# A change to a kernel

A Trainium2 kernel in raw Bass. Each change is traced through the code before it is run; then its result is given, and at the end why.

## The inputs

From the reference program:

~~~python
D_MODEL = 2048
BATCH = 1
SEQ = 1024
DEPTH = 1
CHUNK = 64
EPS = 1e-6
S5_WIDTH = D_MODEL // 2
S5_GROUP = 16
S5_GROUPS = S5_WIDTH // S5_GROUP
S5_STATE = 64
S5_DT_MIN = 1e-3
S5_DT_MAX = 1e-1
RET_HEADS = 8
RET_WIDTH = D_MODEL // 2
RET_V_HEAD = RET_WIDTH // RET_HEADS
RET_QK_HEAD = RET_V_HEAD // 2
RET_QK = RET_HEADS * RET_QK_HEAD
ROPE_BASE = 10000.0
COL_SIZES = (S5_WIDTH, S5_WIDTH, RET_QK, RET_QK, RET_WIDTH, RET_WIDTH, D_MODEL, D_MODEL)
IN_COLS = 2 * S5_WIDTH + 2 * RET_QK + 2 * RET_WIDTH + 2 * D_MODEL
SPLIT_IDX = (S5_WIDTH,
             2 * S5_WIDTH,
             2 * S5_WIDTH + RET_QK,
             2 * S5_WIDTH + 2 * RET_QK,
             2 * S5_WIDTH + 2 * RET_QK + RET_WIDTH,
             2 * S5_WIDTH + 2 * RET_QK + 2 * RET_WIDTH,
             2 * S5_WIDTH + 2 * RET_QK + 2 * RET_WIDTH + D_MODEL)
kernel_name = "hybrid_s5_retention_gated_block"
_drawn_inputs = setup_inputs
def setup_inputs(seed: int = 0) -> dict:
    key = jax.random.key(seed)
    ks = jax.random.split(key, 20)
    f32 = jnp.float32
    nrm = lambda k, s: jax.random.normal(k, s, f32)
    x = nrm(ks[0], (BATCH, SEQ, D_MODEL))
    norm_pre = 1.0 + 0.01 * nrm(ks[1], (DEPTH, D_MODEL))
    w_in = nrm(ks[2], (DEPTH, D_MODEL, IN_COLS)) * D_MODEL ** -0.5
    lam_re = -0.5 + 0.01 * nrm(ks[3], (DEPTH, S5_GROUPS, S5_STATE))
    lam_im = (math.pi * jnp.arange(S5_STATE, dtype=f32))[None, None, :] + 0.01 * nrm(ks[4], (DEPTH, S5_GROUPS, S5_STATE))
    log_step = jax.random.uniform(ks[5], (DEPTH, S5_GROUPS), f32, math.log(S5_DT_MIN), math.log(S5_DT_MAX))
    s5_b_re = nrm(ks[6], (DEPTH, S5_GROUPS, S5_STATE, S5_GROUP)) * (2 * S5_GROUP) ** -0.5
    s5_b_im = nrm(ks[7], (DEPTH, S5_GROUPS, S5_STATE, S5_GROUP)) * (2 * S5_GROUP) ** -0.5
    s5_c_re = nrm(ks[8], (DEPTH, S5_GROUPS, S5_GROUP, S5_STATE)) * (2 * S5_STATE) ** -0.5
    s5_c_im = nrm(ks[9], (DEPTH, S5_GROUPS, S5_GROUP, S5_STATE)) * (2 * S5_STATE) ** -0.5
    s5_d = nrm(ks[10], (DEPTH, S5_WIDTH))
    w_glu = nrm(ks[11], (DEPTH, S5_WIDTH, S5_WIDTH)) * S5_WIDTH ** -0.5
    b_glu = 0.01 * nrm(ks[12], (DEPTH, S5_WIDTH))
    w_proj_s5 = nrm(ks[13], (DEPTH, S5_WIDTH, D_MODEL)) * S5_WIDTH ** -0.5
    w_proj_ret = nrm(ks[14], (DEPTH, RET_WIDTH, D_MODEL)) * RET_WIDTH ** -0.5
    w_out = nrm(ks[15], (DEPTH, D_MODEL, D_MODEL)) * D_MODEL ** -0.5
    norm_post = 1.0 + 0.01 * nrm(ks[16], (DEPTH, D_MODEL))
    return {"x": x, "norm_pre": norm_pre, "w_in": w_in, "lam_re": lam_re, "lam_im": lam_im,
            "log_step": log_step, "s5_b_re": s5_b_re, "s5_b_im": s5_b_im, "s5_c_re": s5_c_re,
            "s5_c_im": s5_c_im, "s5_d": s5_d, "w_glu": w_glu, "b_glu": b_glu,
            "w_proj_s5": w_proj_s5, "w_proj_ret": w_proj_ret, "w_out": w_out, "norm_post": norm_post}
def setup_inputs(seed=0):
    import zlib
    import numpy as np
    out = dict(_drawn_inputs(seed))
    spreads = {}
    factors = {'norm_pre': 10.707,
     'lam_re': 64.0,
     'lam_im': 17.397,
     'log_step': 18.164,
     's5_b_re': 34.561,
     's5_b_im': 33.483,
     's5_c_re': 34.828,
     's5_c_im': 35.524,
     'b_glu': 28.37,
     'norm_post': 46.858}
    for name, (base, spread) in spreads.items():
        noise = np.random.default_rng([zlib.crc32(name.encode()), seed]).standard_normal(out[name].shape)
        drawn = base * np.exp(spread * noise) if base else spread * noise
        out[name] = __import__('jax').numpy.asarray(drawn.astype(out[name].dtype))
    for name, factor in factors.items():
        out[name] = (out[name] * factor).astype(out[name].dtype)
    return out
~~~

## The kernel

This version passes the check below. Parts that the changes do not touch are left out, as marked.

~~~python
import math
from contextlib import ExitStack
import numpy as np
import concourse.bass as bass
from concourse import mybir
F32 = mybir.dt.float32
F32R = mybir.dt.float32r
I32 = mybir.dt.int32
ALU = mybir.AluOpType
ACT = mybir.ActivationFunctionType
AX_X = mybir.AxisListType.X
P = 128
D_MODEL = 2048
SEQ = 1024
# ... lines 15 to 17 left out
GROUP = 16
GROUPS = S5_WIDTH // GROUP
HEADS = 8
V_HEAD = S5_WIDTH // HEADS
QK_HEAD = V_HEAD // 2
ROPE_BASE = 10000.0
HALF = SEQ // 2
COLS = 512
STEP = 8
CHUNKS = SEQ // STEP
HC = CHUNKS // 2
BLOCK = 128
BLOCKS = SEQ // BLOCK
LEAD = GROUP * (STEP - 1)
# ... lines 32 to 34 left out
TILES = (8, 8, 8, 8, 8, 8, 8, 4, 8, 8, 4, 4, 4, 4, 8, 8)
BASE = tuple(7 * sum(TILES[:g]) for g in range(len(TILES) + 1))
# ... lines 37 to 39 left out
GU, GV, GZR, GZS, GGS0, GQK, GGS1, GGLU, GGR0, GGR1, GWS0, GWS1, GWR0, GWR1, GO0, GO1 = range(16)
ROWS_OUT = (GV, GO0, GO1)
ORDER = tuple((0, 5, 1, 2, 3, 4, 6) if g == GU else tuple(range(7)) for g in range(len(TILES)))
OP_BASE = {GU: 0, GO0: 56, GGLU: 112, GWS0: 140, GWR0: 168}
A21_RET = 196
OPS = 200
# ... lines 46 to 49 left out
KEEP = {3: 2, 4: 1, 5: 0, 6: 3}
# ... lines 51 to 53 left out
COL_OF = (0, 1, 1, 0)
# ... lines 55 to 58 left out
def step_of(g, p, k):
    return BASE[g] + ORDER[g].index(p) * TILES[g] + k
def ended(s):
    if not 0 <= s < STEPS:
        return None
    g, p, k = place(s)
    return (g, p) if k == TILES[g] - 1 else None
# ... lines 66 to 72 left out
    order = {S1: 0, S2: 1, S4: 2, S3: 3}[p]
# ... lines 74 to 81 left out
    order = {1: 0, 2: 1, 4: 2, 6: 3}
# ... lines 83 to 85 left out
def bz_before(g):
    return sum(t // 4 for t in TILES[:g]) + (g > GU)
# ... lines 88 to 94 stand in the diff
    return dve_before(g) + dve_takes(g).index(p) + 1
def bx_count(g, k):
# ... lines 97 to 99 left out
GATE_STEP = {BASE[GWS0 + n // 4] + GATE_AT[GWS0 + n // 4][n % 4]: n for n in range(16)}
ADD_STEP = {BASE[GWS0 + n // 4] + ADD_AT[GWS0 + n // 4][n % 4]: n for n in range(16)}
def loads_until(g, k):
# ... lines 103 to 109 stand in the diff
        def sem(name):
            return ctx.enter_context(nc.semaphore(name))
        bx = sb("bx", [P, 8, COLS])
        by = sb("by", [P, 8, COLS])
# ... lines 114 to 120 left out
        work = sb("work", [P, 23200])
        eye_sb = sb("eye_sb", [P, P])
        ones_sb = sb("ones_sb", [P, P])
# ... lines 124 to 132 left out
        rstd_out = sb("rstd_out", [P, 8])
# ... lines 134 to 139 left out
        def area(a, n):
            return work[:, a:a + n]
# ... lines 142 to 146 left out
        pow_re = area(21568, 576).rearrange("p (j g) -> p j g", j=9)
        pow_im = area(22144, 576).rearrange("p (j g) -> p j g", j=9)
# ... lines 149 to 157 stand in the diff
        lags = area(10240, 2048).rearrange("p (j r m) -> p j r m", j=8, r=2)
        b_ring = area(12288, 2048).rearrange("p (s g c n) -> p s g c n", s=2, g=8, c=2)
# ... lines 160 to 200 left out
        o_row = area(0, 16384).rearrange("p (i n) -> p i n", i=8)
        gain_row = area(16384, 2048)
        x_ring = area(18432, 4096).rearrange("p (s n) -> p s n", s=2)
        x_sum_rows = {0: x_ring[:, 0, :], 1: x_ring[:, 1, :], 4: by[:, 0:4, :].rearrange("p k m -> p (k m)"),
# ... lines 205 to 218 left out
        std_ready, rstd_ready = sem("std_ready"), sem("rstd_ready")
# ... lines 220 to 226 left out
        step_done = sem("step_done")
        act_evac, dve_evac, half_evac = sem("act_evac"), sem("dve_evac"), sem("half_evac")
# ... lines 229 to 232 left out
        rates_ready, rates_full, rates_copied, rates_stored = [sem(f"rates_{w}") for w in ("ready", "full", "copied", "stored")]
        factors_loaded = [sem(f"factors_loaded{n}") for n in range(2)]
        m2_ready, m2_stored = sem("m2_ready"), [sem(f"m2_stored{n}") for n in range(4)]
# ... lines 236 to 264 left out
        out_squared, gained = sem("out_squared"), sem("gained")
        rows_normed, out_std = sem("rows_normed"), sem("out_std")
        rows_loaded = [sem(f"rows_loaded{n}") for n in range(2)]
        late_loaded = sem("late_loaded")
        rows_ready, out_stored = sem("rows_ready"), sem("out_stored")
        bank_done, row_scaled, row_added = sem("bank_done"), sem("row_scaled"), sem("row_added")
        block = ctx.enter_context(nc.Block())
        def half_row(n):
            return slice(D_MODEL // 2 * n, D_MODEL // 2 * (n + 1))
        def kept(b):
            return keep[:, b, :]
        def kept_4(b):
            return keep[:, b, :].rearrange("p (n m) -> p n m", n=4)
# ... lines 278 to 300 left out
        def main_banks(g):
            a = 4 * (g % 2)
            return psum[:, a:a + 4, :]
        def side_banks(g):
            a = 4 - 4 * (g % 2)
            return psum[:, a:a + 4, :]
# ... lines 307 to 327 left out
        def op_block(first, n=4):
# ... lines 329 to 334 left out
        def _(sp):
# ... lines 336 to 426 left out
            def load_mats(n):
# ... lines 428 to 432 left out
                    sp.wait_ge(y_full, n - 4)
                sp.dma_start(y_mats[n % 5][:, 0, :], m1p[n]).then_inc(y_mat_loaded[n % 4], 16)
# ... lines 435 to 448 stand in the diff
                sp.dma_start(in_mats[:, j % 6, :], m2d[j]).then_inc(mat_loaded[j % 4], 16)
            def load_zs(n):
# ... lines 451 to 453 left out
                sp.dma_start(zs_ring[:, n % 2, :].rearrange("p (k m) -> p k m", k=4),
                             spill[1, i, 4 * c:4 * c + 4].rearrange("k p m -> p k m")).then_inc(zs_loaded[n % 2], 16)
            def load_qk(n):
# ... lines 457 to 460 left out
                rows = slice(64 * par + 32 * two, 64 * par + 32 * two + 32)
# ... lines 462 to 464 left out
            def load_table(n):
                if n == 0:
                    sp.wait_ge(gz_ready, 4)
                dst, src = ((area(16384, 1024), dmat), (zeta_sb, zeta), (xi_sb, xi))[n]
                sp.dma_start(dst, src).then_inc(qkv_loaded, 16)
# ... lines 470 to 490 left out
            for s in range(STEPS):
# ... lines 492 to 547 left out
                if g == GZR and 20 <= at < 36 and at % 2 == 0:
# ... lines 549 to 561 stand in the diff
                        load_m2(j)
                if g == GQK and at == 14:
                    sp.wait_ge(step_in_full, 16)
                    sp.wait_ge(m1_stored, 17 * 16)
                if g == GQK and 14 <= at < 16:
                    sp.dma_start(rope_sb[:, at - 14], rope[at - 14]).then_inc(rope_loaded, 16)
# ... lines 568 to 578 left out
                if g == GGS1 and 6 <= at < 14:
                    sp.dma_start(g_t[:, at - 6], turned[8 + at - 6].rearrange("(t q c) -> q t c", t=STEP, q=P)).then_inc(g_loaded, 16)
                if g == GGS1 and at == 14:
                    sp.dma_start(rope_last[:, 0:2], rope[1]).then_inc(rope_loaded, 16)
                if g == GGS1 and at == 17:
                    for b in range(4):
# ... lines 585 to 592 stand in the diff
                        sp.wait_ge(kept_stored[b], store_until(GQK, b))
                if g == GGR0 and 24 <= at < 54:
# ... lines 595 to 598 left out
                if g == GGR1 and at in (16, 19, 22, 25):
# ... lines 600 to 606 left out
                    first = A21_RET if (i, c) == (1, 0) else OP_BASE[GWR0] + 4 * ((A11, A12), (A11, A22))[i][c]
# ... lines 608 to 622 left out
                if g == GO1 and at in (44, 46):
                    n = at // 2 - 22
                    sp.wait_ge(split, 2 * (step_of(g, 4, TILES[g] - 1) + 1))
                    sp.wait_ge(rows_loaded[n], 48)
                    sp.dma_start(x_sum_rows[4 - n], x[4 - n]).then_inc(rows_loaded[n], 16)
                if g == GO1 and at == 48:
                    sp.wait_ge(gained, 4)
                    sp.wait_ge(out_squared, 16)
                    sp.wait_ge(rows_loaded[0], 64)
                    sp.dma_start(x_sum_rows[7], x[7]).then_inc(rows_loaded[0], 16)
                if g == GO1 and at in (53, 55):
                    n = (at - 43) // 2
                    sp.wait_ge(split, 2 * (step_of(g, 5, TILES[g] - 1) + 1))
# ... lines 636 to 644 stand in the diff
            for dst, src in ((ones_sb[:, :], ones), (sign_sb[:, :], signs), (d_sb, d_rep), (eye_sb[:, :], eye),
                             (bglu_sb[:, :], b_glu), (gdec_sb[:, :], gdec)):
# ... lines 647 to 788 left out
            def load_zr(n):
                i, first = n // 4, BLOCK * (n % 4)
# ... lines 791 to 797 left out
            for n in range(BLOCKS):
                pool.wait_ge(z_scaled, 2 * n + 2)
                i, first = n // 4, BLOCK * (n % 4)
# ... lines 801 to 818 left out
        def _(act):
            A = nc.scalar
# ... lines 821 to 823 left out
            def square_row(n):
                act.wait_ge((rows_loaded[0], rows_loaded[1], late_loaded, gain_row_loaded)[n % 4], 16 * (n // 4 + 1))
                A.activation(x_rows[n], x_rows[n], ACT.Square, accum_out=x_sum[:, n:n + 1]).then_inc(squared, 1)
            def root(i):
                act.wait_ge(squared, 8 - 4 * i)
                src = x_sum[:, 4 - 4 * i:8 - 4 * i]
                A.activation(x_rstd[:, i, :], src, ACT.Sqrt, scale=1.0 / D_MODEL, bias=eps_sb[:, 0:1]).then_inc(std_ready, 1)
            def take_norm(i):
                act.wait_ge(sums_done, 2 - i)
                A.activation(rstd[i], psum[:, 5 - 4 * i, :], ACT.Copy).then_inc(std_ready, 1)
                if i == 0:
                    A.activation(rstd_step, psum[:, 5, :].rearrange("p (c t) -> p t c", t=STEP), ACT.Copy).then_inc(std_ready, 1)
# ... lines 836 to 841 stand in the diff
            def heads(s):
# ... lines 843 to 910 left out
            def evacuate(g, p):
                act.wait_ge(step_done, step_of(g, p, TILES[g] - 1) + 1)
                b = {0: 0, 1: 1, 2: 2, 4: 3, 5: 0, 6: 3}[p]
                free(b, g)
                banks = product_banks(g, p)
                func = ACT.Copy
                if p == 6:
                    func = {GZR: ACT.Silu, GZS: ACT.Silu, GGS0: ACT.Sigmoid, GGS1: ACT.Sigmoid,
                            GGR0: ACT.Sigmoid, GGR1: ACT.Sigmoid}.get(g, ACT.Copy)
                if p == 6 and g == GGLU:
                    for n in range(4):
                        done = A.activation(kept_4(b)[:, n, :], banks[:, n, :], ACT.Sigmoid, bias=bglu_sb[:, n:n + 1])
                    done.then_inc(act_evac, 1)
                elif p == 6 and g in HALVES:
                    A.activation(kept_4(b)[:, 0:2], banks[:, 0:2], func).then_inc(half_evac, 1)
                    A.activation(kept_4(b)[:, 2:4], banks[:, 2:4], func).then_inc(act_evac, 1)
                else:
                    A.activation(kept_view(g, b), bank_view(g, banks), func).then_inc(act_evac, 1)
# ... lines 929 to 944 left out
            def store(g, p, parts=range(4)):
# ... lines 946 to 962 left out
                else:
                    act.dma_start(spilled(g, b), kept_4(b)).then_inc(kept_stored[b], 16)
            def squares(g, p, first=0, blocks=4):
# ... lines 966 to 980 stand in the diff
            m_junk = ret_state[:, :, :].rearrange("p a n -> p (a n)")
            def root_rows(i):
                act.wait_ge(rows_normed, 2 * i + 1)
                A.activation(rstd_out[:, ROWS_OF[i]], rstd_out[:, ROWS_OF[i]], ACT.Sqrt, scale=1.0 / D_MODEL,
# ... lines 985 to 1003 stand in the diff
                act.wait_ge(m2_ready, j + 1)
                act.dma_start(m2d[j], m2_stage[:, j % 4].rearrange("p g c n -> p (g c n)")).then_inc(m2_stored[j % 4], 16)
# ... lines 1006 to 1035 left out
            def retain():
                act.wait_ge(kept_stored[1], store_until(GGR0, 1))
                act.wait_ge(kept_stored[2], store_until(GGR0, 2))
                for n in range(BLOCKS):
# ... lines 1040 to 1054 left out
                    A.activation(o_rstd[:, n % 2, :], o_sum[:, n % 2, :], ACT.Sqrt, scale=1.0 / V_HEAD, bias=eps_sb[:, 0:1]
                                 ).then_inc(ostd_ready, 1)
                    act.wait_ge(o_inverse, n + 1)
# ... lines 1058 to 1063 stand in the diff
                if over in EARLY:
# ... lines 1065 to 1076 stand in the diff
                    take_first()
                if s == 18:
                    evacuate(GU, 5)
# ... lines 1080 to 1085 left out
                over = ended(s - 3)
                if over and over[1] in ((1, 2, 4) if over[0] == GU else (0, 1, 2, 6)) and over != (GO1, 6) and over not in EARLY:
                    evacuate(*over)
                if over == (GZR, 6):
                    take_states()
                if over == (GQK, 6):
                    take_y()
# ... lines 1093 to 1100 stand in the diff
                    else:
                        shape(*over)
                over = (GU, 5) if s == 49 else ended(s - 6)
                if over and over[1] >= 3 and stored(over[0]) and over[0] != GQK and (over != (GU, 5) or s == 49) and over != (GU, 6):
# ... lines 1105 to 1107 left out
                over = ended(s - 10)
# ... lines 1109 to 1112 left out
                if s == BASE[GQK] + 55:
                    shift(0)
                if s == BASE[GGS1]:
# ... lines 1116 to 1122 stand in the diff
                if s == STEPS:
                    squares(GO1, 6, 0, 1)
                    squares(GO1, 6, 1, 1)
                    root_rows(1)
# ... lines 1127 to 1132 stand in the diff
            steps = [0]
            def then(ins):
# ... lines 1135 to 1166 left out
            def scan_factors(n):
                for par in (n // 2,):
                    rows = slice(64 * par, 64 * par + 64)
# ... lines 1170 to 1174 left out
            def inputs_scaled(n):
                if n == 0:
                    dve.wait_ge(params_loaded, 4 * 16)
                    then(V.tensor_scalar(cc_p, cc_p, sign_sb[:, 0:1], None, ALU.mult))
                    then(V.tensor_scalar(bb_q, bb_q, sign_sb[:, 1:2], None, ALU.mult))
                elif n == 1:
                    tt(bb_p, bb_p, by_group(par_re), ALU.mult)
                elif n == 2:
                    tt(b_tmp, bb_q, by_group(par_im), ALU.mult)
                elif n == 3:
                    tt(bb_p, bb_p, b_tmp, ALU.add)
                else:
                    V.memset(zeros, 0.0).then_inc(cleared, 1)
            def rate_part(n):
                top, low = slice(0, 64), slice(64, 128)
                def over_steps(a):
                    return a.unsqueeze(1).broadcast_to([P, STEP, GROUPS])
                if n == 0:
                    then(V.tensor_copy(s4[top], par_re[top]))
                    then(V.tensor_copy(s4[low], par_im[low]))
                    then(V.tensor_scalar(s5[top], par_im[top], -1.0, None, ALU.mult))
                    then(V.tensor_copy(s5[low], par_re[low]))
                elif n == 1:
                    tt(rates, over_steps(s4), pow_re[:, 0:8][:, ::-1, :], ALU.mult)
                elif n == 2:
                    tt(rates_turned.rearrange("p b n -> p (b n)").rearrange("p (i g) -> p i g", i=STEP), over_steps(s5),
                       pow_im[:, 0:8][:, ::-1, :], ALU.mult)
                else:
                    V.tensor_tensor(rates, rates, rates_turned.rearrange("p b n -> p (b n)").rearrange("p (i g) -> p i g", i=STEP),
                                    ALU.add).then_inc(rates_ready, 1)
            def m2_part(n):
                part, what = divmod(n, 3)
                stage, b_j, rate_j = m2_stage[:, part % 4], b_ring[:, part % 2], rate_ring[:, part % 2]
                def both(c):
                    return rate_j[:, :, c:c + 1, :].broadcast_to([P, 8, 2, 64])
                if what == 0:
                    dve.wait_ge(factors_loaded[part % 2], 32 * (part // 2 + 1))
                    if part >= 4:
                        dve.wait_ge(m2_stored[part % 4], 16)
                    tt(stage, b_j, both(0), ALU.mult)
                elif what == 1:
                    if part:
                        dve.wait_ge(m2_ready, part)
                    else:
                        dve.wait_ge(lag_full, 4)
                    tt(m2_tmp, b_j[:, :, ::-1, :], both(1), ALU.mult)
                else:
                    tt(stage[:, :, 0, :], stage[:, :, 0, :], m2_tmp[:, :, 0, :], ALU.subtract)
                    V.tensor_tensor(stage[:, :, 1, :], stage[:, :, 1, :], m2_tmp[:, :, 1, :], ALU.add).then_inc(m2_ready, 1)
# ... lines 1224 to 1297 left out
            def evacuate(g, p):
                dve.wait_ge(step_done, step_of(g, p, TILES[g] - 1) + 1)
                b = KEEP[p]
                dve.wait_ge(act_evac, 4 * g + (4 if g == GU and p == 4 else {3: 3, 4: 2, 5: 1, 6: 4}[p]))
                banks = product_banks(g, p)
                V.tensor_tensor(kept_view(g, b), bank_view(g, banks), kept_view(g, b), ALU.add).then_inc(dve_evac, 1)
# ... lines 1304 to 1500 left out
            def block_of_m(n):
                i, c = n % 2, (1, 1, 0, 0)[n % 4]
                first = 8 * (n // 4 % 2) + 4 * c
# ... lines 1504 to 1506 left out
            def gate_product(n):
# ... lines 1508 to 1512 left out
                else:
                    dve.wait_ge(dve_evac, dve_count(g, p))
                if g < GWR0:
                    if n == 0:
                        dve.wait_ge(yr_ops_stored, 4 * 16)
                    V.tensor_tensor(block_of_m(n), gates_of(n), kept_4(b), ALU.mult).then_inc(gated, 1)
                else:
                    V.tensor_tensor(gates_of(n), gates_of(n), kept_4(b), ALU.mult).then_inc(weighted, 1)
# ... lines 1521 to 1524 left out
            def take_rows(g, p):
# ... lines 1526 to 1532 stand in the diff
                if g == GO0 and p == 3:
# ... lines 1534 to 1539 stand in the diff
                col = COLS * (2 + COL_OF[KEEP[6]])
                dve.wait_ge(bank_done, n + 1)
                dve.wait_ge(out_squared, 28 + n + 1)
                V.tensor_tensor(o_row[:, 4 + n, col:col + COLS], main_banks(GO1)[:, n, :], gain_row[:, col:col + COLS],
                                ALU.mult).then_inc(gained, 1)
            def sum_rows(i):
                dve.wait_ge(out_squared, 28 + 2 * i)
                V.tensor_reduce(rstd_out[:, ROWS_OF[i]], ssq[:, ROWS_OF[i], :], AX_X, ALU.add).then_inc(rows_normed, 1)
            def invert_rows(i):
                dve.wait_ge(out_std, i + 1)
# ... lines 1550 to 1556 stand in the diff
                    dve.wait_ge(rows_loaded[int(n in (1, 3))], {0: 48, 1: 48, 3: 64, 4: 64, 7: 80}[n])
                cols = half_row(half)
                V.scalar_tensor_tensor(o_row[:, n, cols], o_row[:, n, cols], rstd_out[:, n:n + 1], x_sum_rows[n][:, cols],
                                       ALU.mult, ALU.add).then_inc(rows_ready, 1)
# ... lines 1561 to 1563 left out
            for s in range(STEPS + TAIL):
# ... lines 1565 to 1580 left out
                if s == BASE[GZR] + 1:
# ... lines 1582 to 1589 stand in the diff
                    weights_summed(step_of(g, 6, k))
# ... lines 1591 to 1597 stand in the diff
                if over == (GQK, 6):
                    take_y()
                if over == (GGR0, 6):
                    retain()
                for part in range(3):
                    over = ended(s - 4 - part)
                    if over == (GQK, 5):
                        rotate(5, part)
                    over = ended(s - 4 - 2 * part)
# ... lines 1607 to 1610 left out
                over = ended(s - 7)
                if over and over[0] == GGLU and over[1] >= 3:
                    finish_glu(over[1])
                over = ended(s - 5)
                if s in GATE_STEP:
                    gate_product(GATE_STEP[s])
                if s in ADD_STEP and ADD_STEP[s] >= 8:
# ... lines 1618 to 1633 stand in the diff
                    for k in T1_AT.get(at, ()):
                        weights_summed(step_of(GU, 1, k))
# ... lines 1636 to 1662 left out
                if g == GV:
                    if 5 <= at < 8:
# ... lines 1665 to 1674 stand in the diff
                           d_sb[:, 16:32].unsqueeze(1).broadcast_to([P, 8, GROUP]), ALU.mult)
                    if 19 <= at < 51 and (at - 19) % 4 < 3:
                        m3_part((at - 19) // 4 * 3 + (at - 19) % 4)
# ... lines 1678 to 1685 stand in the diff
                        dve.wait_ge(lag_full, 4)
# ... lines 1687 to 1709 left out
                if g == GGR1:
# ... lines 1711 to 1714 left out
                    if at in (37, 39, 41, 44):
                        if at == 44:
# ... lines 1717 to 1723 stand in the diff
                    finish_row(3, 1)
                    invert_rows(1)
                    finish_row(4, 0)
                    gain_bank(2)
                    gain_bank(3)
# ... lines 1729 to 1735 stand in the diff
        def _(pe):
            T = nc.tensor
            def spread_norm(i):
# ... lines 1739 to 1743 left out
                T.matmul(psum[:, 5 - 4 * i, :], ones_sb[:, :], rstd[i], start=True, stop=True).then_inc(sums_done, 1)
            def banks_free(g, p):
                if g == GV and p < 2:
                    pe.wait_ge(dve_evac, dve_count(GU, 6 if p else 4))
# ... lines 1748 to 1753 left out
                elif g == GU and p in (1, 2):
                    pe.wait_ge(std_ready, 2 if p == 1 else 6)
# ... lines 1756 to 1762 left out
                elif p in (2, 3, 4):
# ... lines 1764 to 1772 stand in the diff
                    pe.wait_ge(state_in_act, 6)
# ... lines 1774 to 1779 left out
            def multiply(s):
                g, p, k = place(s)
                r = s % RING
                if k == 0:
# ... lines 1784 to 1792 stand in the diff
                    else:
# ... lines 1794 to 1808 left out
            def multiply_last():
                for n in range(4):
                    cols = slice(P * n, P * n + P)
                    for s in (STEPS - 2, STEPS - 1):
                        r = s % RING
                        for part in range(3):
# ... lines 1815 to 1819 left out
                            b = b_lo if part == 2 else b_hi
# ... lines 1821 to 1838 stand in the diff
                            two = bb_p[:, 8 * j + 2 * q:8 * j + 2 * q + 2, :].rearrange("p g h -> p (g h)")
                            done = T.matmul(psum[32 * q:32 * q + 32, j // 2, cols], two,
                                            m3_all[:, 8 * j + 2 * q + r, 0:STEP, :].rearrange("p t h -> p (t h)"), start=True, stop=True)
                    if j % 2:
                        done.then_inc(lag_full, 1)
            def step_inputs():
                pe.wait_ge(dve_evac, dve_before(GZS))
# ... lines 1846 to 1878 left out
            def scores(n):
# ... lines 1880 to 1882 left out
                for a in range(4):
                    for par in range(2):
                        rows = slice(64 * par, 64 * par + 64)
# ... lines 1886 to 1907 left out
            def retain():
                pe.wait_ge(cleared, 2)
                for n in range(BLOCKS):
# ... lines 1911 to 1926 left out
                    for a in range(4 if n else 0):
                        for par in range(2):
                            rows = slice(64 * par, 64 * par + 64)
# ... lines 1930 to 1946 left out
                        turn_k(n + 1)
# ... lines 1948 to 1956 stand in the diff
                if s == BASE[GGS1]:
                    outputs()
                if s == BASE[GGR0] + 53:
                    pe.wait_ge(dve_evac, dve_before(GGR1))
# ... lines 1961 to 1965 left out
                if s == BASE[GGR1] + 3:
                    turn_o(BLOCKS - 1)
                if s < STEPS - 2:
# ... lines 1969 to 1974 stand in the diff
    log_g = np.log1p(-np.exp2(-5.0 - np.arange(HEADS)))
    idx = np.arange(BLOCK)
    scale = QK_HEAD ** -0.5
# ... lines 1978 to 1985 left out
    gdec = np.repeat(np.exp(BLOCK * log_g).reshape(4, 2).T, QK_HEAD, axis=0)
    return [np.ascontiguousarray(a, dtype=np.float32) for a in (dmat, zeta, xi, gdec)]
def rope_table():
    half = QK_HEAD // 2
# ... lines 1990 to 1994 left out
def layouts(x, norm_pre, w_in, lam_re, lam_im, log_step, s5_b_re, s5_b_im, s5_c_re, s5_c_im,
# ... lines 1996 to 2000 left out
    at = np.cumsum([0, S5_WIDTH, S5_WIDTH, 512, 512, S5_WIDTH, S5_WIDTH, D_MODEL, D_MODEL])
# ... lines 2002 to 2025 left out
    dmat, zeta, xi, gdec = retention_tables()
    xs = x[0]
    arrays = {
# ... lines 2029 to 2042 left out
        "b_turned": np.tile(b_rows, (1, STEP, 1)),
    }
    return {n: np.ascontiguousarray(a) for n, a in arrays.items()}
def kernel(**inputs):
# ... lines 2047 to 2050 left out
    args = {n: nc.dram_tensor(f"in_{n}", a.shape, F32, kind="ExternalInput").ap() for n, a in arrays.items()}
    args["aops"] = nc.dram_tensor("aops", (OPS, P, COLS), F32, kind="Internal").ap()
# ... lines 2053 to 2059 stand in the diff
    args["m3d"] = nc.dram_tensor("m3d", (8, P, 1024), F32, kind="Internal").ap()
    args["out"] = nc.dram_tensor("out_rows", (SEQ // P, P, D_MODEL), F32, kind="ExternalOutput").ap()
    build_program(nc, **args)
    r = run_bass_kernel_spmd(nc, [{f"in_{n}": a for n, a in arrays.items()}], core_ids=[0])
    return r.results[0]["out_rows"].reshape(1, SEQ, D_MODEL)
~~~

## The check

Each version is built for the chip and then run in the instruction-level simulator with its race detector on. The run must end, and the outputs must be finite and agree with the reference within bounds. A version can fail by a data race, a semaphore race, a deadlock, NaN or inf, wrong values, a read of memory that it has not written, or a refusal by the build. The simulator fills memory that was never written with NaN and refuses most reads of bytes that still belong to an earlier tile.

## Change 1, to the kernel above

~~~diff
--- before.py
+++ after.py
@@ -88,7 +88,7 @@
 def b22_count(g):
     return 2 if g == GU else bz_before(g) + 1
 def dve_takes(g):
-    return [3, 5, 4, 6] if g == GU else [3, 4, 5]
+    return {GU: [3, 5, 4, 6], GO1: [3, 4]}.get(g, [3, 4, 5])
 def dve_before(g):
     return sum(len(dve_takes(i)) for i in range(g))
 def dve_count(g, p):
@@ -103,7 +103,7 @@
     return sum(t > k for t in TILES[:g + 1])
 def build_program(nc, x, xT, wstream, gain_in, gain_out, b_glu, lam_re, lam_im, log_step,
                   b_ri, b_ir, c_ri, c_ir, d_rep, signs, eye, ones, dmat, zeta, xi,
-                  gdec, rope, b_turned, aops, spill, vrows, turned, qrep, padded, m1p, m2d, m3d, out):
+                  gdec, rope, b_turned, aops, spill, vrows, turned, turned_rates, padded, m1p, m2d, m3d, out):
     with ExitStack() as ctx:
         def sb(name, shape, dt=F32):
             return ctx.enter_context(nc.sbuf_tensor(name, shape, dt))
@@ -149,9 +149,9 @@
         m3_all = area(0, 9216).rearrange("p (g t h) -> p g t h", g=GROUPS, t=STEP + 1)
         def by_gh(a):
             return area(a, 1024).rearrange("p (g h) -> p g h", g=GROUPS)
-        bb_p, bb_q, b_tmp, cc_p, cc_q = [by_gh(a) for a in (9216, 10240, 12288, 13312, 14336)]
+        bb_p, bb_q, b_tmp, cc_p, cc_q = [by_gh(a) for a in (9216, 10240, 11264, 13248, 14272)]
         zeros = area(12288, 8 * LEAD).rearrange("p (j m) -> p j m", j=8)
-        m3_tmp = area(15360, 1152).rearrange("p (g t h) -> p g t h", g=8, t=STEP + 1)
+        m3_tmp = area(15296, 1152).rearrange("p (g t h) -> p g t h", g=8, t=STEP + 1)
         rates = area(16512, 512).rearrange("p (i g) -> p i g", i=STEP)
         rates_turned = area(17024, 512).rearrange("p (b n) -> p b n", b=4)
         d_diag = area(20544 + 64 * 14, 128).rearrange("p (j h) -> p j h", j=8)
@@ -435,14 +435,15 @@
                 sp.dma_start(y_mats[n % 5][:, 1, :], m3d[n]).then_inc(y_mat_loaded[n % 4], 16)
             def load_factors(j):
                 if j == 0:
-                    sp.wait_ge(rates_stored, 8 * 16)
+                    sp.wait_ge(rates_stored, 16)
                     sp.wait_ge(m3_ready, 8)
                     sp.wait_ge(m1_stored, 16)
                 if j >= 2:
                     sp.wait_ge(m2_ready, j - 1)
                 sp.dma_start(b_ring[:, j % 2].rearrange("p g c n -> p (g c n)"), b_turned[j]).then_inc(factors_loaded[j % 2], 16)
+                rows = turned_rates.rearrange("b (i g) n -> (b i) (g n)", i=2)[:, 1024 * j:1024 * j + 1024]
                 sp.dma_start(rate_ring[:, j % 2].rearrange("p g c n -> p (g c n)"),
-                             qrep.rearrange("i h n -> (i h) n")[:, 1024 * j:1024 * j + 1024]).then_inc(factors_loaded[j % 2], 16)
+                             rows.unsqueeze(1).broadcast_to([STEP, GROUP, 1024])).then_inc(factors_loaded[j % 2], 16)
             def load_m2(j):
                 if j >= 4:
                     sp.wait_ge(mat_loaded[j % 4], 16)
@@ -549,13 +550,15 @@
                     j = (at - 20) // 2
                     sp.dma_start(u_step[:, 8 * j:8 * j + 8, :], turned[j].rearrange("(p g c) -> p g c", p=P, g=8)
                                  ).then_inc(s5_loaded, 16)
-                if g == GZR and (at in (5, 6) or 14 <= at < 36 and at % 4 == 2):
-                    load_factors(at - 5 if at < 14 else (at - 6) // 4)
-                if g == GZR and at == 47:
+                if (g, at) == (GV, 53):
+                    load_factors(0)
+                if g == GZR and 12 <= at < 40 and at % 4 == 0:
+                    load_factors((at - 8) // 4)
+                if g == GZR and at == 48:
                     for n in range(4):
                         sp.wait_ge(m2_stored[n], 32)
-                if g == GZR and 47 <= at < 53:
-                    load_m2(at - 47)
+                if g == GZR and 48 <= at < 54:
+                    load_m2(at - 48)
                 if g == GZS and at == 4:
                     for j in range(6, 8):
                         sp.wait_ge(step_in_full, 2 * (j - 6) + 2)
@@ -585,8 +588,8 @@
                         sp.wait_ge(kept_stored[b], store_until(GZS, b))
                 if g == GGS1 and at in (17, 20, 38, 42):
                     load_zs((17, 20, 38, 42).index(at))
-                if g == GGR0 and at in (2, 4, 6):
-                    load_table(at // 2 - 1)
+                if g == GGR0 and at in (18, 20, 22):
+                    load_table((at - 18) // 2)
                 if g == GGR0 and at == 24:
                     sp.wait_ge(ys_stored, 7 * 16)
                     for b in range(4):
@@ -636,9 +639,12 @@
                     sp.wait_ge(summed, sums_before(g, 6, TILES[g] - 1) + 1)
                     sp.wait_ge(late_loaded, 16 * (n - 2))
                     sp.dma_start(x_sum_rows[n], x[n]).then_inc(late_loaded, 16)
-            for n, piece in enumerate((0, 0, 1, 1, 3, 3, 4, 4, 5, 5, 6, 6, 7, 7)):
+            for n, piece in enumerate((0, 0, 1, 1, 3, 3, 4, 4, 5, 5, 6, 6)):
                 sp.wait_ge(rows_ready, n + 1)
                 sp.dma_start(out[piece][:, half_row(n % 2)], o_row[:, piece, half_row(n % 2)]).then_inc(out_stored, 16)
+            for half in range(2):
+                sp.wait_ge(row_scaled, 4 + half)
+                sp.dma_start(out[7][:, half_row(half)], o_row[:, 7, half_row(half)]).then_inc(out_stored, 16)
             sp.wait_ge(out_stored, 14 * 16)
         @block.gpsimd
         def _(pool):
@@ -836,6 +842,9 @@
             def give_back():
                 act.wait_ge(first_scaled, 1)
                 A.activation(token_as_step(product_banks(GU, 2)), by_step(kept(3)), ACT.Copy).then_inc(std_ready, 1)
+            def give_back_last():
+                act.wait_ge(dve_evac, dve_count(GO1, 3))
+                A.activation(side_banks(GO1), kept_4(0), ACT.Copy).then_inc(std_ready, 1)
             act.wait_ge(setup_step, 1)
             A.activation(rstd[1][:, 0:1], eps_sb[:, 0:1], ACT.Sqrt)
             act.wait_ge(gain_loaded, 16)
@@ -966,15 +975,22 @@
                 b = KEEP[p]
                 if (g, p) == (GO1, 6):
                     act.wait_ge(bank_done, first + 1)
+                elif (g, p) == (GO1, 5):
+                    act.wait_ge(gained, 7 + first)
                 elif p == 6:
                     act.wait_ge(act_evac, 4 * g + 4)
                 else:
                     act.wait_ge(dve_evac, dve_count(g, p))
                 for n in range(first, first + blocks):
+                    if (g, p) == (GO1, 5):
+                        act.wait_ge(gained, 7 + n)
                     count = 16 * (g - GO0) + 4 * (p - 3) + n
                     if count:
                         act.wait_ge(out_squared, count)
-                    block_n = main_banks(g)[:, n, :] if (g, p) == (GO1, 6) else kept_4(b)[:, n, :]
+                    if g == GO1 and p >= 5:
+                        block_n = (main_banks(g) if p == 6 else side_banks(g))[:, n, :]
+                    else:
+                        block_n = kept_4(b)[:, n, :]
                     A.activation(m_junk, block_n, ACT.Square,
                                  accum_out=ssq[:, 4 * HALF_OF[b] + n, 2 * (g - GO0) + COL_OF[b]:2 * (g - GO0) + COL_OF[b] + 1]
                                  ).then_inc(out_squared, 1)
@@ -985,19 +1001,16 @@
                              bias=eps_sb[:, 0:1]).then_inc(out_std, 1)
             def scale_row(n, half):
                 act.wait_ge(rows_normed, 2)
-                act.wait_ge(gained, 7)
+                act.wait_ge(gained, 10)
                 A.activation(o_row[:, n, half_row(half)], o_row[:, n, half_row(half)], ACT.Copy, scale=rstd_out[:, n:n + 1]
                              ).then_inc(row_scaled, 1)
             def take_rates():
                 act.wait_ge(rates_full, 1)
                 A.activation(rates_turned.rearrange("p b n -> p (b n)"), psum[:, 3, :], ACT.Copy).then_inc(rates_copied, 1)
                 act.wait_ge(rates_copied, 1)
-                for i in range(STEP):
-                    rows = slice(64 * (i % 2), 64 * (i % 2) + 64)
-                    act.dma_start(qrep[i].rearrange("h (g n) -> g h n", g=GROUPS),
-                                  rates_turned[rows, i // 2, :].unsqueeze(1).broadcast_to([GROUPS, GROUP, P])).then_inc(rates_stored, 16)
-            def take_lags():
-                for n in range(4):
+                act.dma_start(turned_rates.rearrange("b p n -> p b n"), rates_turned).then_inc(rates_stored, 16)
+            def take_lags(half):
+                for n in (2 * half, 2 * half + 1):
                     act.wait_ge(lag_full, n + 1)
                     A.activation(lags[:, 2 * n:2 * n + 2].rearrange("p j r m -> p (j r m)"), psum[:, n, :], ACT.Copy).then_inc(lags_kept, 1)
             def store_m2(j):
@@ -1058,6 +1071,13 @@
                     for a in range(4):
                         last = A.activation(o_n[:, 0, a, :], o_n[:, 0, a, :], ACT.Copy, scale=o_rstd[:, n % 2, a:a + 1])
                     last.then_inc(o_scaled_act, 1)
+            def finish_last():
+                act.wait_ge(rows_normed, 6)
+                A.activation(ones_sb[:, :], eye_sb[:, :], ACT.Copy, scale=rstd_out[:, 7:8]).then_inc(row_scaled, 1)
+                for half in range(2):
+                    act.wait_ge(bank_done, 6 + 2 * half)
+                    A.activation(o_row[:, 7, half_row(half)].rearrange("p (n m) -> p n m", n=2),
+                                 side_banks(GO1)[:, 2 * half:2 * half + 2, :], ACT.Copy).then_inc(row_scaled, 1)
             ROW_AT = (8, 9, 11, 12, 17, 18, 19, 20)
             for s in range(STEPS + TAIL):
                 over = ended(s - 3)
@@ -1065,12 +1085,12 @@
                     evacuate(*over)
                 if s < STEPS:
                     heads(s)
-                if s == BASE[GV] + 54:
+                if s == BASE[GV] + 38:
                     take_rates()
-                if s == BASE[GZR]:
-                    take_lags()
-                if BASE[GZR] + 12 <= s < BASE[GZR] + 44 and (s - BASE[GZR]) % 4 == 0:
-                    store_m2((s - BASE[GZR] - 12) // 4)
+                if s in (BASE[GV] + 54, BASE[GV] + 55):
+                    take_lags(s - BASE[GV] - 54)
+                if BASE[GZR] + 14 <= s < BASE[GZR] + 46 and (s - BASE[GZR]) % 4 == 2:
+                    store_m2((s - BASE[GZR] - 14) // 4)
                 if s in ROW_AT:
                     square_row(ROW_AT.index(s))
                 if s == 9:
@@ -1093,8 +1113,10 @@
                 if over == (GGR0, 6):
                     retain()
                 over = ended(s - 5)
-                if ended(s - 3) == (GO1, 5) or ended(s - 4) == (GO1, 5):
-                    squares(GO1, 5, 2 * (s - BASE[GO1] - 50), 2)
+                if s == BASE[GO1] + 37:
+                    give_back_last()
+                if s in (BASE[GO1] + 49, BASE[GO1] + 50):
+                    squares(GO1, 5, 2 * (s - BASE[GO1] - 49), 2)
                 elif over and over[1] >= 3 and over not in ((GO1, 5), (GO1, 6)):
                     if over[0] in (GO0, GO1):
                         squares(*over)
@@ -1116,7 +1138,7 @@
                     shift(1)
                 if s == BASE[GO1] + 36:
                     A.activation(x_rstd[:, 0, 0:1], eps_sb[:, 0:1], ACT.Sqrt)
-                if s == BASE[GO1] + 53:
+                if s == BASE[GO1] + 52:
                     root_rows(0)
                     scale_row(2, 0)
                     scale_row(2, 1)
@@ -1127,6 +1149,7 @@
                     squares(GO1, 6, 2, 1)
                     squares(GO1, 6, 3, 1)
                     root_rows(2)
+                    finish_last()
         @block.vector
         def _(dve):
             V = nc.vector
@@ -1526,7 +1549,9 @@
                 b = KEEP[p]
                 i = HALF_OF[b]
                 col = COLS * (2 * (g - GO0) + COL_OF[b])
-                if p == 6:
+                if (g, p) == (GO1, 5):
+                    dve.wait_ge(step_done, step_of(GO1, 5, 7) + 1)
+                elif p == 6:
                     dve.wait_ge(act_evac, 4 * g + 4)
                 else:
                     dve.wait_ge(dve_evac, dve_count(g, p))
@@ -1534,6 +1559,11 @@
                     dve.wait_ge(gain_row_loaded, 48)
                     for op in (A11, S4, S3, A12, A22):
                         dve.wait_ge(op_stored[op], 64)
+                if (g, p) == (GO1, 5):
+                    for n in range(4):
+                        V.tensor_tensor(o_row[:, n, col:col + COLS], side_banks(g)[:, n, :], gain_row[:, col:col + COLS],
+                                        ALU.mult).then_inc(gained, 1)
+                    return
                 V.tensor_tensor(o_row[:, 4 * i:4 * i + 4, col:col + COLS], kept_4(b),
                                 gain_row[:, col:col + COLS].unsqueeze(1).broadcast_to([P, 4, COLS]), ALU.mult).then_inc(gained, 1)
             def gain_bank(n):
@@ -1550,7 +1580,7 @@
                 V.reciprocal(rstd_out[:, ROWS_OF[i]], rstd_out[:, ROWS_OF[i]]).then_inc(rows_normed, 1)
             def finish_row(n, half):
                 dve.wait_ge(rows_normed, 2 if n < 4 else 4 if n < 6 else 6)
-                dve.wait_ge(gained, 7 if n < 4 else n + 4)
+                dve.wait_ge(gained, 10 if n < 4 else n + 7)
                 if n in (5, 6):
                     dve.wait_ge(late_loaded, 16 * (n - 1))
                 else:
@@ -1582,8 +1612,6 @@
                     add_d()
                 if s == BASE[GGR1] + 2:
                     decay_scores(1)
-                if ended(s - 3) == (GO1, 5):
-                    evacuate(GO1, 5)
                 if s < STEPS:
                     rests(s)
                 if s < STEPS and g == GO1 and p == 5:
@@ -1591,7 +1619,7 @@
                 if scanning:
                     scan_sum(c, 1)
                 over = ended(s - 3)
-                if over and over[1] in dve_takes(over[0]) and over not in ((GU, 5), (GO1, 5)):
+                if over and over[1] in dve_takes(over[0]) and over != (GU, 5):
                     evacuate(*over)
                 if over == (GZR, 6):
                     take_states()
@@ -1618,16 +1646,15 @@
                     add_to_m(ADD_STEP[s])
                 if over and over[0] == GO1 and 3 <= over[1] < 5:
                     take_rows(*over)
+                if g == GO1 and at == 49:
+                    take_rows(GO1, 5)
                 if g == GO1 and at == 50:
-                    take_rows(GO1, 5)
+                    sum_rows(0)
                 if g == GO1 and at == 51:
-                    sum_rows(0)
-                if g == GO1 and at == 52:
                     invert_rows(0)
                     finish_row(0, 0)
-                    finish_row(0, 1)
-                if g == GO1 and at in (53, 55):
-                    finish_row(1, (at - 53) // 2)
+                if g == GO1 and 52 <= at < 56:
+                    finish_row((0, 1, 1, 3)[at - 52], (1, 0, 1, 0)[at - 52])
                 if g == GO1 and 1 <= at < 5:
                     take_rows(GO0, at + 2)
                 if g == GU:
@@ -1665,10 +1692,10 @@
                         inverse_rates(at - 5)
                     if 8 <= at < 11:
                         factors(at - 8)
-                    if at in (9, 11, 12, 13, 14):
-                        inputs_scaled((9, 11, 12, 13, 14).index(at))
-                    if 14 <= at < 18:
-                        rate_part(at - 14)
+                    if at in (9, 38, 42, 46, 11):
+                        inputs_scaled((9, 38, 42, 46, 11).index(at))
+                    if at in (12, 14, 16, 17):
+                        rate_part((12, 14, 16, 17).index(at))
                     if at == 18:
                         dve.wait_ge(consts_loaded, 6 * 16)
                         tt(d_diag, d_sb[:, 0:8].unsqueeze(2).broadcast_to([P, 8, GROUP]),
@@ -1678,8 +1705,8 @@
                     if 19 <= at < 35 and (at - 19) % 4 == 3:
                         scan_factors((at - 19) // 4)
                 if g == GZR:
-                    if 8 <= at < 40 and at % 4 < 3:
-                        m2_part((at - 8) // 4 * 3 + at % 4)
+                    if 10 <= at < 42 and (at - 10) % 4 < 3:
+                        m2_part((at - 10) // 4 * 3 + (at - 10) % 4)
                     if at == 41:
                         for n in range(2):
                             dve.wait_ge(m3_stored[n], 64)
@@ -1717,7 +1744,6 @@
                             dve.wait_ge(yr_summed, 1)
                         sum_y(y_r, s_ret, yr_loaded, yr_summed, (37, 39, 41, 44).index(at))
                 if s == STEPS:
-                    finish_row(3, 0)
                     gain_bank(0)
                     gain_bank(1)
                     sum_rows(1)
@@ -1729,7 +1755,7 @@
                     sum_rows(2)
                     finish_row(4, 1)
                     invert_rows(2)
-                    for n in (5, 6, 7):
+                    for n in (5, 6):
                         finish_row(n, 0)
                         finish_row(n, 1)
         @block.tensor
@@ -1764,9 +1790,13 @@
                     pe.wait_ge(act_evac, 4 * g + p - 1)
                 elif g == GU and p == 6:
                     pe.wait_ge(dve_evac, dve_count(g, 3))
+                elif (g, p) == (GO1, 5):
+                    pe.wait_ge(std_ready, 7)
                 elif p in (5, 6) and g != GU:
                     pe.wait_ge(dve_evac, dve_count(g, p - 2))
             def between_done(g, p):
+                if (g, p) == (GV, 5):
+                    pe.wait_ge(rates_copied, 1)
                 if g == GZR and p == 0:
                     pe.wait_ge(lags_kept, 4)
                 if g == GZS and p == 0:
@@ -1784,9 +1814,9 @@
                     banks_free(g, p)
                     between_done(g, p)
                 banks = product_banks(g, p)
-                first = k == 0 and (p in (0, 1) or p == 5 and g != GU or (g, p) == (GU, 6))
+                first = k == 0 and (p in (0, 1) or p == 5 and g not in (GU, GO1) or (g, p) == (GU, 6))
                 last = k == TILES[g] - 1
-                on = p in (2, 3, 4) or p == 6 and g != GU or p == 5 and g == GU
+                on = p in (2, 3, 4) or p == 6 and g != GU or p == 5 and g in (GU, GO1)
                 for part in range(3):
                     if part == 0:
                         pe.wait_ge(head, 2 * s + 2)
@@ -1821,18 +1851,28 @@
                             done = T.matmul(main_banks(GO1)[:, n, :], a[:, r, cols], b[:, r, :], start=False,
                                             stop=s == STEPS - 1 and part == 2, skip_group_check=True)
                     done.then_inc(bank_done, 1)
+            def add_last():
+                pe.wait_ge(gained, 10)
+                pe.wait_ge(out_squared, 28)
+                pe.wait_ge(rows_loaded[0], 80)
+                for n in range(4):
+                    T.matmul(side_banks(GO1)[:, n, :], eye_sb[:, :], x_sum_rows[7][:, COLS * n:COLS * n + COLS], start=True, stop=False)
+                pe.wait_ge(row_scaled, 3)
+                pe.wait_ge(gained, 14)
+                for n in range(4):
+                    T.matmul(side_banks(GO1)[:, n, :], ones_sb[:, :], o_row[:, 7, COLS * n:COLS * n + COLS], start=False, stop=True
+                             ).then_inc(bank_done, 1)
             def turn_rates():
-                pe.wait_ge(dve_evac, dve_count(GV, 5))
+                pe.wait_ge(dve_evac, dve_count(GV, 3))
                 pe.wait_ge(rates_ready, 1)
                 for n in range(4):
                     last = T.transpose(psum[:, 3, P * n:P * n + P], rates[:, 2 * n:2 * n + 2, :].rearrange("p i g -> p (i g)"),
                                        eye_sb[:, :])
                 last.then_inc(rates_full, 1)
             def make_lags():
+                pe.wait_ge(dve_evac, dve_count(GV, 5))
                 pe.wait_ge(m3_ready, 8)
                 for j in range(8):
-                    if j == 6:
-                        pe.wait_ge(rates_copied, 1)
                     for r in range(2):
                         cols = slice(256 * (j % 2) + P * r, 256 * (j % 2) + P * r + P)
                         for q in range(4):
@@ -1948,9 +1988,9 @@
                     if n:
                         turn_o(n - 1)
             for s in range(STEPS):
+                if s == BASE[GV] + 37:
+                    turn_rates()
                 if s == BASE[GV] + 52:
-                    turn_rates()
-                if s == BASE[GV] + 54:
                     make_lags()
                 if s == BASE[GZS]:
                     step_inputs()
@@ -1969,6 +2009,7 @@
                     multiply(s)
                 elif s == STEPS - 2:
                     multiply_last()
+                    add_last()
                 if s in (11, 19):
                     spread_norm(s == 11)
 def retention_tables():
@@ -2053,7 +2094,7 @@
     args["spill"] = nc.dram_tensor("spill", (7, 2, 8, P, COLS), F32, kind="Internal").ap()
     args["vrows"] = nc.dram_tensor("vrows", (8, P, 1024), F32, kind="Internal").ap()
     args["turned"] = nc.dram_tensor("turned", (16, P * SEQ), F32, kind="Internal").ap()
-    args["qrep"] = nc.dram_tensor("qrep", (STEP, GROUP, GROUPS * P), F32, kind="Internal").ap()
+    args["turned_rates"] = nc.dram_tensor("turned_rates", (4, P, P), F32, kind="Internal").ap()
     args["padded"] = nc.dram_tensor("padded", (8, P, LEAD + P), F32, kind="Internal").ap()
     args["m1p"] = nc.dram_tensor("m1p", (8, P, 1024), F32, kind="Internal").ap()
     args["m2d"] = nc.dram_tensor("m2d", (8, P, 1024), F32, kind="Internal").ap()
~~~

### Trace

1. Hunks in order:
- `dve_takes`: GO1 becomes [3, 4]. The DRAM argument `qrep` becomes `turned_rates`.
- Areas: `b_tmp` 11264, `cc_p` 13248, `cc_q` 14272, `m3_tmp` 15296.
- SP: `load_factors` waits `rates_stored` 16 and reads a broadcast; factor 0 moves to GV 53, factors 1..7 to GZR 12..36. `load_m2` moves to 48..53 and tables to GGR0 18, 20, 22. Row 7 is stored on `row_scaled` 4 and 5.
- ACT: `give_back_last`, squares of GO1 p5 from PSUM, `gained` 10, one rates store, `take_lags` in halves, `finish_last`, moved steps.
- DVE: p5 gained from PSUM bank by bank; `finish_row` counts and order; `inputs_scaled`, `rate_part`, `m2_part` moved.
- PE: GO1 p5 waits `std_ready` 7 and accumulates; `add_last`; GV 5 waits `rates_copied`; `turn_rates` at GV 37, `make_lags` at GV 52.
- DRAM `turned_rates` is (4, P, P).

2. `dve_takes` counts: GO1 is the last group, so no `dve_before(g)` changes. `dve_count(GO1, 5)` would raise. The printed callers with p=5 are `squares` and `take_rows`, and both branch away first. DVE's `evacuate` is reached only for members of `dve_takes`. Nothing printed calls it.

3. Areas: `bb_q` is 10240–11264, `b_tmp` 11264–12288, `zeros` 12288–13184, `cc_p` 13248–14272, `cc_q` 14272–15296, `m3_tmp` 15296–16448, `rates` from 16512. They are disjoint. `lags` (10240–12288) covers `bb_q` and `b_tmp`. Could ACT overwrite `b_tmp` early? Its last read is `inputs_scaled(3)` at GV 46; `make_lags` waits `m3_ready` 8, whose last part runs at DVE step 49, and ACT waits `lag_full`. Ordered. `b_ring` covers `zeros`, `cc_p` and part of `cc_q`; `load_factors(0)` waits `m3_ready` 8 and `m1_stored` 16, as before.

4. `inputs_scaled` at 38, 42, 46: `at - 19` is 19, 23, 27, each 3 mod 4, so no m3 part shares a slot. `bb_p` is read by `make_lags`, after `m3_ready` 8. Whether `par_re` survives to step 42 depends on lines left out (`scan_factors`, areas); no printed line overwrites it. Parts of `rate_part` at 12, 14, 16, 17 follow `factors` at 8..10.

5. Rates path: GV=1, side banks 0..3. p3 ends at 31 and is drained at 34; `turn_rates` at 37 waits `dve_count(GV, 3)`, then writes bank 3. p5 starts at 40 with start set in that same bank. Can it clobber the transpose? `between_done` waits `rates_copied` 1, raised by ACT at 38. Closed. `eye_sb`: DVE waits `consts_loaded` at GV 18, before its evacuation at 34, which PE awaits.

6. Rates layout: bank 3 column block b, partition 64*i2+g, holds step 2b+i2. The DMA stores [b, p, n]. On load, `(b i)` has stride 8192 with b stride 16384, so it merges; `(g n)` is contiguous. A slice of 1024 is eight groups times 128. The broadcast [8, 16, 1024] fills destination partition 16i+h, the order `(i h)` had. Its dimensions differ from the destination's [128, 1024] while the count, 131072, agrees. A source may repeat by the Trainium skill's DMA page; whether the builder wants equal shapes is not stated. One DMA gives 16, matching `rates_stored` 16.

7. Factors: j=1 at GZR 12, j=2 at 16 waits `m2_ready` 1 from DVE step 12, j=7 at 36 waits 6 from DVE step 32. DVE starts part j at 10+4j, after SP's 8+4j. Stage reuse: part 4 at 26 waits store 0, issued by ACT at 14; part 7 at 38 waits store 3 at 26. The last store is at 42, before SP's wait of 32 at 48. Could SP stop at GV 53 because the first `m1_stored` increment comes later on its own queue? The zero store is left out. `zeros` are cleared at 11 and no printed line puts the store later.

8. Lags: `make_lags` at 52 waits `dve_count(GV, 5)`, drained at 50, then fills banks 0..3 while p6 uses 4..7. The removed wait on `rates_copied` is covered by `between_done`. ACT takes banks 0, 1 at 54 and 2, 3 at 55 on `lag_full` 1..4; GZR p0 waits `lags_kept` 4. Tables at 18..22 still precede the GGR0 loads at 24.

9. `std_ready`: two `root`, `take_norm(1)` one, `take_norm(0)` two, `give_back` one, so 6; `give_back_last` makes 7. It writes banks 0..3 for GO1 (15) at 37 after p3 was evacuated; p4 runs in 4..7, since p6 waits for p4 and uses `main_banks`. Are the accumulate bits set? ScalarE leaves the bits alone, by the Trainium skill's PSUM page; the earlier GO1 matmuls in the side banks set them, and p5 has no start. So p5 adds to kept 0, which DVE used to do. The copy of keep 0 is ordered through `act_evac`, then `dve_evac`.

10. Counts of `gained`: GO0 four, GO1 p3 and p4 two, p5 four, banks four: 6, 10, 14. ACT's square of bank n waits 7+n, after DVE's read of bank n, so the two never read one bank together. `out_squared`: 16+8+4=28, last 32. DVE `sum_rows(0)` at 50 waits 28, issued by ACT at 50; `invert_rows(0)` at 51 waits `out_std` from ACT 52, whose heads need only DVE work already issued. `finish_row` 4, 5, 6 wait 11, 12, 13, the banks 0, 1, 2.

11. `add_last`: PE waits `gained` 10 and `out_squared` 28, so both readers of banks 0..3 are done, and `rows_loaded[0]` 80, x row 7. Eye times x starts each bank. ACT writes diagonal rstd into `ones_sb` after `rows_normed` 6 and raises `row_scaled` to 3 (after two `scale_row`). PE waits 3 and `gained` 14, so all of o_row 7 is written. `bank_done` runs 4 to 8; ACT waits 6 and 8, each half read by PE before it is overwritten. The result is x + rstd * o, as `finish_row` gave. ACT's `root_rows(2)` and squares precede `finish_last` and need `bank_done` 4 at most: no cycle.

12. Stores: `rows_ready` order is 0,0,1,1,3 in the loop, then 3,4,4,5,5,6,6: twelve. `row_scaled` reaches 5. `out_stored` gets 12+2=14 here. These agree with `14 * 16`.

13. No printed line fails. The riskiest access is p5 accumulating onto ACT-written banks, closed by `pe.wait_ge(std_ready, 7)` with the bits left set. Residual doubts are the broadcast DMA's shape, the left-out zero store and the lifetime of `par_re`. The forecast is a pass.

Verdict before the run: it passes the check (chance of passing: 80 in 100).

### Result

The version passed the check. It also gave the right result on a Trainium2 chip.

## Why change 1 passed

A near version failed with a data race:

~~~text
RaceCondition: Single-core race (core 0)
WRITE(work) without proper synchronization with prior op READ(work) that updates m2_stored0 to 32, but this WRITE only waited on m2_stored0 >= 16. Both are SDMA packets (numbered per (queue, engine) ring, over the whole run, in the order their producers registered them): prior is packets on HWDGE queue of Activation (qActDynamicHW) engines 0,1,2,3,4,5,6,7,8,9,10,11,12,13,14,15 (#29 on engine 0); current is packets on HWDGE queue of SP (qSPDynamicHW) engines 0,1,2,3,4,5,6,7,8,9,10,11,12,13,14,15 (#265 on engine 0): different DMA queues, and nothing but a waited semaphore orders packets across q [cut]
[cut]
~~~

From that version to this one:

~~~diff
--- before.py
+++ after.py
@@ -553,12 +553,13 @@
                 if (g, at) == (GV, 53):
                     load_factors(0)
-                if g == GZR and 14 <= at < 40 and at % 4 == 2:
-                    load_factors((at - 10) // 4)
-                if g == GZR and 47 <= at < 53:
-                    sp.wait_ge(m2_stored[(at - 47) % 4], 16 * ((at - 47) // 4 + 1))
-                    load_m2(at - 47)
+                if g == GZR and 12 <= at < 40 and at % 4 == 0:
+                    load_factors((at - 8) // 4)
+                if g == GZR and at == 48:
+                    for n in range(4):
+                        sp.wait_ge(m2_stored[n], 32)
+                if g == GZR and 48 <= at < 54:
+                    load_m2(at - 48)
                 if g == GZS and at == 4:
                     for j in range(6, 8):
-                        sp.wait_ge(m2_stored[j % 4], 32)
                         sp.wait_ge(step_in_full, 2 * (j - 6) + 2)
                         load_m2(j)
@@ -1089,6 +1090,6 @@
                 if s in (BASE[GV] + 54, BASE[GV] + 55):
                     take_lags(s - BASE[GV] - 54)
-                if BASE[GZR] + 16 <= s < BASE[GZR] + 48 and (s - BASE[GZR]) % 4 == 0:
-                    store_m2((s - BASE[GZR] - 16) // 4)
+                if BASE[GZR] + 14 <= s < BASE[GZR] + 46 and (s - BASE[GZR]) % 4 == 2:
+                    store_m2((s - BASE[GZR] - 14) // 4)
                 if s in ROW_AT:
                     square_row(ROW_AT.index(s))
@@ -1705,6 +1706,6 @@
                         scan_factors((at - 19) // 4)
                 if g == GZR:
-                    if 12 <= at < 44 and at % 4 < 3:
-                        m2_part((at - 12) // 4 * 3 + at % 4)
+                    if 10 <= at < 42 and (at - 10) % 4 < 3:
+                        m2_part((at - 10) // 4 * 3 + (at - 10) % 4)
                     if at == 41:
                         for n in range(2):
~~~

The place most easily broken is the first `load_m2` in GZR. `load_m2(j)` writes `in_mats[:, j % 6, :]`, while `store_m2(j)` reads `m2_stage[:, j % 4]` on the ACT queue. The area lines for both are left out. The message, a WRITE(work) by SP against a READ(work) that takes `m2_stored0` to 32, shows that they share bytes of `work`.

Eight stores over four semaphores give each one two increments of 16. The near version waited `16 * ((at - 47) // 4 + 1)`, so 16 before `load_m2(0)`. That covers store 0 but not store 4, which raises `m2_stored[0]` to 32. The read is therefore store 4, the only one that takes `m2_stored[0]` to 32. The write is one of `load_m2(0)` to `load_m2(3)`, since `load_m2(4)` waits for 32; the message does not say which.

This version runs `for n in range(4): sp.wait_ge(m2_stored[n], 32)` at GZR 48, before any load, so all eight stores have landed. The kernel before the change held the same loop at 47. Issuing the last store at 42 instead of 44 orders nothing.

The deciding rule comes from the message, that nothing but a waited semaphore orders different DMA queues. The Trainium skill's DMA page agrees: completion semaphores are the ordering available, and the full count means that the data has landed.

The trace in hindsight. The forecast was right. Step 7 decided it most nearly: it has the last store at 42 and SP's wait of 32 at 48. It treats that only as a count, and never asks whether the `load_m2` destination overlies `m2_stage`. Step 13 ranks the GO1 p5 accumulation as riskiest instead; no run shown tests that choice.

Step 4 has one slip: `par_re` is read by `inputs_scaled(1)` at GV 38, and the operand read at GV 42 by `inputs_scaled(2)` is `par_im`, which it does not name. 

Step 10's claim about the ACT heads, step 7's zero store, step 4's `par_re` lifetime and the use of `product_banks` in steps 5 and 9 rest on left-out lines. The pass settles that the build accepts the [8, 16, 1024] broadcast source against 128 rows, that the zero store causes no stall, and that `par_re` at GV 38 and `par_im` at GV 42 give right values. The chip run also gave the right result.

To carry over. When DMA loads on one queue reuse bytes that stores on another queue read, count every store per semaphore and check that the wait before the first load covers the last store from the overlapped bytes, not just the store with the matching index.
